# A change to a kernel

A Trainium2 kernel in raw Bass. Each change is traced through the code before it is run; then its result is given, and at the end why.

## The inputs

From the reference program:

~~~python
D_MODEL = 1024
BATCH = 1
SEQ = 512
DEPTH = 2
DEC_BATCH = 8
DEC_SEQ = 8
PAST_LEN = 2048
PAGE_SIZE = 128
N_HEADS = 16
HEAD_DIM = D_MODEL // N_HEADS
KV_HEADS = 2
GROUP = N_HEADS // KV_HEADS
IDX_HEADS = 8
IDX_DIM = 64
TOPK_MAX = 256
WINDOW = 128
N_BUCKETS = 32
MAX_DISTANCE = 128
D_FF = 2688
RMS_EPS = 1e-6
Q_BLOCK = 128
N_A_LAYERS = (DEPTH + 1) // 2
N_B_LAYERS = DEPTH // 2
QW = N_HEADS * HEAD_DIM
KVW = KV_HEADS * HEAD_DIM
A_SPLITS = (QW, QW + KVW, QW + 2 * KVW, QW + 2 * KVW + IDX_HEADS * IDX_DIM,
            QW + 2 * KVW + IDX_HEADS * IDX_DIM + IDX_DIM)
A_IN = A_SPLITS[-1] + IDX_HEADS
B_SPLITS = (QW, QW + KVW)
B_IN = QW + 2 * KVW
NEG = float(np.finfo(np.float32).min)
kernel_name = 'hybrid_dsa_swa_macaron_step'
_drawn_inputs = setup_inputs
def setup_inputs(seed: int = 0) -> dict:
    key = jax.random.key(seed)
    ks = jax.random.split(key, 18)
    n_pages = PAST_LEN // PAGE_SIZE
    n_pool = (5 * DEC_BATCH * n_pages) // 4
    def nrm(k, shape, scale=1.0):
        return jax.random.normal(k, shape, jnp.float32) * scale
    page_table = jax.random.permutation(ks[5], n_pool)[:DEC_BATCH * n_pages].reshape(DEC_BATCH, n_pages).astype(jnp.int32)
    return {
        'x_prompt': nrm(ks[0], (BATCH, SEQ, D_MODEL)),
        'x_sample': nrm(ks[1], (DEC_BATCH, DEC_SEQ, D_MODEL)),
        'cache_kv': nrm(ks[2], (N_A_LAYERS, n_pool, PAGE_SIZE, 2, KV_HEADS, HEAD_DIM)),
        'cache_idx': nrm(ks[3], (N_A_LAYERS, n_pool, PAGE_SIZE, IDX_DIM)),
        'state_win_kv': nrm(ks[4], (N_B_LAYERS, DEC_BATCH, WINDOW, 2, KV_HEADS, HEAD_DIM)),
        'page_table': page_table,
        'rel_bias': nrm(ks[6], (N_BUCKETS, N_HEADS), 0.5),
        'ffn_norm': 1.0 + nrm(ks[7], (DEPTH, 2, D_MODEL), 0.1),
        'ffn_w_gate': nrm(ks[8], (DEPTH, 2, D_MODEL, D_FF), D_MODEL ** -0.5),
        'ffn_w_up': nrm(ks[9], (DEPTH, 2, D_MODEL, D_FF), D_MODEL ** -0.5),
        'ffn_w_down': nrm(ks[10], (DEPTH, 2, D_FF, D_MODEL), D_FF ** -0.5),
        'mix_norm': 1.0 + nrm(ks[11], (DEPTH, D_MODEL), 0.1),
        'a_w_in': nrm(ks[12], (N_A_LAYERS, D_MODEL, A_IN), D_MODEL ** -0.5),
        'a_w_out': nrm(ks[13], (N_A_LAYERS, QW, D_MODEL), QW ** -0.5),
        'b_w_in': nrm(ks[14], (N_B_LAYERS, D_MODEL, B_IN), D_MODEL ** -0.5),
        'b_w_out': nrm(ks[15], (N_B_LAYERS, QW, D_MODEL), QW ** -0.5),
        'b_sinks': nrm(ks[16], (N_B_LAYERS, N_HEADS)),
        'final_norm': 1.0 + nrm(ks[17], (D_MODEL,), 0.1),
    }
def setup_inputs(seed=0):
    import zlib
    import numpy as np
    out = dict(_drawn_inputs(seed))
    spreads = {}
    factors = {'b_sinks': 5.248}
    for name, (base, spread) in spreads.items():
        noise = np.random.default_rng([zlib.crc32(name.encode()), seed]).standard_normal(out[name].shape)
        drawn = base * np.exp(spread * noise) if base else spread * noise
        out[name] = jnp.asarray(drawn.astype(out[name].dtype))
    for name, factor in factors.items():
        out[name] = (out[name] * factor).astype(out[name].dtype)
    return out
~~~

## The kernel

This version passes the check below. Parts that the changes do not touch are left out, as marked.

~~~python
import math
from contextlib import ExitStack
import concourse.bass as bass
import numpy as np
from concourse import mybir
F32 = mybir.dt.float32
F32R = mybir.dt.float32r
BF16 = mybir.dt.bfloat16
ALU = mybir.AluOpType
ACT = mybir.ActivationFunctionType
AX = mybir.AxisListType.X
P = 128
D = 1024
ND = D // P
SEQ = 512
NQT = SEQ // P
NB, NT = 8, 8
NS = NB * NT
TOK = SEQ + NS
# ... lines 20 to 23 left out
HEADS, HD, KVH = 16, 64, 2
GRP = HEADS // KVH
# ... lines 26 to 30 left out
NEAR = P + NT
TOPK_P = min(256, SEQ // 4)
TOPK_S = min(256, KEYS // 4)
QW, KVW = HEADS * HD, KVH * HD
# ... lines 35 to 38 left out
NBUCK, MAXD = 32, 128
# ... lines 40 to 54 left out
class Steps:
    def __init__(self, eng, sem):
        self.eng, self.sem, self.n, self.i, self.per = eng, sem, 0, None, 0
    def mark(self, ins):
        ins.then_inc(self.sem, 1)
        self.n += 1
    def settle(self):
        self.eng.wait_ge(self.sem, self.n if self.i is None else self.i * self.per + self.n)
    def done(self, ins):
        self.mark(ins)
        self.settle()
# ... lines 66 to 70 left out
def mixer_memory(sb, L):
    m = {}
    def mb(c, name, shape, dt=F32):
        m[name] = sb(c, name + L, shape, dt)
    with ExitStack() as c:
# ... lines 76 to 90 left out
        if L == "A":
# ... lines 92 to 95 left out
            with ExitStack() as c2:
                mb(c2, "kv0", [P, NPG, 2 * KVW])
                mb(c2, "kv1", [P, NPG, 2 * KVW])
            with ExitStack() as c2:
                mb(c2, "scp", [P, NQT - 1, SEQ])
                mb(c2, "scp_pad", [P, NPG * 2 * KVW - (NQT - 1) * SEQ])
                mb(c2, "p", [P, 2, KVH, SEQ])
                mb(c2, "pt", [P, KVH, NQT, P])
                mb(c2, "otok", [P, GRP, KVH, HD])
            mb(c, "kvroom", [P, 2 * NPG * 2 * KVW])
            mb(c, "maskS", [NS, KEYS], BF16)
            mb(c, "selb", [NS, NB, P], BF16)
            mb(c, "qbd", [P, NB, P])
            with ExitStack() as c2:
                mb(c2, "kist", [P, 2, NPG, IDIM])
            with ExitStack() as c2:
                mb(c2, "qT", [P, GRP, TOK])
                with ExitStack() as c3:
                    mb(c3, "strip", [P, KVH, GRP, 2 * P])
                with ExitStack() as c3:
# ... lines 116 to 118 left out
                    mb(c3, "qiS", [P, NB, IH, NT])
                    mb(c3, "r", [P, 2, SEQ])
                    mb(c3, "kiw", [P, NTT, IDIM + IH])
                    mb(c3, "wis", [P, NQT, IH])
# ... lines 123 to 126 left out
                    mb(c3, "tailm", [NS, NT])
            with ExitStack() as c2:
                mb(c2, "KT", [P, 2, PAST])
                mb(c2, "ps", [P, KEYS])
                mb(c2, "pts", [P, NPG + 1, P])
                mb(c2, "os", [P, P])
        else:
            mb(c, "kv", [P, NB, 2 * KVW])
            mb(c, "qbd", [P, NB, P])
            mb(c, "wm", [P, P])
            mb(c, "wmS", [P, NEAR])
            mb(c, "qT", [P, GRP, TOK])
            mb(c, "strip", [P, KVH, GRP, 2 * P])
            mb(c, "vT", [P, TOK])
# ... lines 141 to 150 stand in the diff
    ctx = ExitStack()
    with ctx:
        def sb(c, name, shape, dt=F32):
            return c.enter_context(nc.sbuf_tensor(name, shape, dt))
        def sem(name):
            return ctx.enter_context(nc.semaphore(name))
        X = sb(ctx, "X", [P, ND, TOK])
        XH = sb(ctx, "XH", [P, ND, TOK], F32R)
        XL = sb(ctx, "XL", [P, ND, TOK], F32R)
# ... lines 160 to 164 left out
        ident = sb(ctx, "ident", [P, P])
# ... lines 166 to 181 left out
        psum = ctx.enter_context(nc.psum_tensor("psum", [P, 8, SEQ], F32))
        bank = [psum[:, k, :] for k in range(8)]
# ... lines 184 to 196 left out
                                                 sem("g_out"))
        identb_in, kscr_in = sem("identb_in"), sem("kscr_in")
        fin_x, fin_ps, fin_sb = sem("fin_x"), sem("fin_ps"), sem("fin_sb")
        kiw_out, kv_out, y_out = sem("kiw_out"), sem("kv_out"), sem("y_out")
        carried = sem("carried")
        dve_step, act_step = sem("dve_step"), sem("act_step")
        MS = {L: {k: sem(k + L) for k in (
            "mix_in", "strip_in", "kiw_ps", "kiw_sb", "rep_ps", "wbl_set", "qis_set", "kist_in0", "kist_in1",
            "kict_ps", "kic_set", "dots_ps", "r_set", "r_usedS", "r_usedP", "s_evac", "kvt_ps", "kvt_sb",
            "vnew_ps", "vnew_sb", "qbd_set", "pmask_set", "maskS_set", "selb_in", "strip_set", "qk_ps", "nm_set", "p_set", "pt_ps",
            "pt_evac", "pv_ps", "es_in", "es_set", "o_evac", "ot_ps", "ot_evac", "kv_in0", "kv_in1", "ktS_ps",
            "ktS_evac", "qkS_ps", "nmS_set", "psS_set", "ptS_ps", "ptS_evac", "pvS_ps", "esS_in", "esS_set",
            "osS_set", "otS_ps", "otS_evac", "cm_used")} for L in "AB"}
        def used(n):
            return n + 1 + RING
        def over(name):
            n = dict(ffn=GU_CHUNKS + DN_CHUNKS, inA=A_CHUNKS, inB=B_CHUNKS, out=ND)
            return used(at[name][0] + n[name if name in n else name[:3]] - 1)
        def gh_base(name):
            return NF * int(name[3]) + 1
        norm_of = {0: 0, 1: 4, 2: 1, 3: 2, 4: 5, 5: 3}
        STAT = PS[3]
        def halves(ap):
# ... lines 220 to 226 left out
        def _(sp):
            def chunk(n, i, per, parts):
                s = n % RING
                sp.wait_ge(w_split, n + 1 + per * i)
                for dst, src in parts(WST[s]):
                    sp.dma_start(dst, src).then_inc(stage_in[s], 16)
            def cols(w, c0, width=P):
                v = w.rearrange("(b p) n -> p b n", p=P)
                def parts(st):
                    d = st[:, 0:ND * width].rearrange("p (b c) -> p b c", b=ND)
                    return [(d[h * 64:h * 64 + 64], v[h * 64:h * 64 + 64, :, bass.ds(c0, width)]) for h in range(2)]
                return parts
            def cols_of_group(w, g):
                v = w.rearrange("(b p) n -> p b n", p=P)
                def parts(st):
                    d = st[:, :].rearrange("p (b n c) -> p b n c", b=ND, n=KVH)
                    return [(d[:, :, n], v[:, :, (n * GRP + g) * HD:(n * GRP + g + 1) * HD]) for n in range(KVH)]
# ... lines 244 to 291 left out
            def kv_pages(b):
                ms = MS["A"]
                if b == 0:
                    sp.wait_ge(ms["pmask_set"], NQT - 1)
                elif b == 1:
                    sp.wait_ge(ms["ot_evac"], 2 * NQT)
                else:
                    sp.wait_ge(ms["pvS_ps"], b - 1)
# ... lines 300 to 327 left out
        def _(pool):
# ... lines 329 to 333 left out
            def split(n, i, per, width):
# ... lines 335 to 342 left out
                nc.gpsimd.tensor_tensor(WSP[s][:, 1, 0:width], WST[s][:, 0:width],
                                        WSP[s][:, 0, 0:width].bitcast(F32), ALU.subtract).then_inc(w_split, 1)
# ... lines 345 to 368 left out
        def _(pe):
            mm = nc.tensor.matmul
# ... lines 371 to 426 left out
                    nc.tensor.transpose(bk[0:w, 0:P], m["kT"][:, t * P:t * P + w], ident[:, :])
# ... lines 428 to 437 left out
            def prompt_attention(L, m, ms, aend):
# ... lines 439 to 460 left out
                for u, (i, g) in enumerate(units):
                    k0, nk = key_range(L, i)
                    if g == 0 and i > 0:
                        pe.wait_ge(ms["ot_evac"], 2 * i)
# ... lines 465 to 491 left out
            def sample_attention(L, m, ms):
                npg, ktg, ptg, ring = sample_shape(L)
                LG = sample_logits
                pe.wait_ge(ms["ot_evac"], 2 * NQT)
                pe.wait_ge(ms["qbd_set"], 1)
# ... lines 497 to 499 left out
                def bank_of(kind, b, k):
                    at_ = ring.index((kind, b, k))
                    if at_ > 1:
                        kind0, b0, k0 = ring[at_ - 2]
                        if kind0 == "kt":
                            pe.wait_ge(ms["ktS_evac"], b0 * len(ktg) + k0 + 1)
                        else:
                            pe.wait_ge(ms["ptS_evac"], b0 * len(ptg) + k0 + 1)
                    return bank[5 + at_ % 2]
                def keys(b):
                    if L == "A":
                        pe.wait_ge(ms[f"kv_in{b % 2}"], 16 * NPG * (b // 2 + 1))
                    else:
                        pe.wait_ge(ms["kv_in0"], 16)
                    for k, pages in enumerate(ktg):
                        bk = bank_of("kt", b, k)
                        for c, j in enumerate(pages):
                            src = m[f"kv{b % 2}"][:, j, 0:KVW] if L == "A" else m["kv"][:, b, 0:KVW]
                            ins = nc.tensor.transpose(bk[:, c * P:(c + 1) * P], src, ident[:, :])
                        ins.then_inc(ms["ktS_ps"], 1)
                def logits(b):
                    pe.wait_ge(ms["ktS_evac"], len(ktg) * (b + 1))
                    if b:
                        pe.wait_ge(ms["psS_set"], b)
                    q = m["qbd"][:, b, :]
                    for c in range(0, npg * PAGE, SEQ):
                        w = min(SEQ, npg * PAGE - c)
                        if L == "A":
                            mm(LG[:, c:c + w], m["selb"][:, b, :], m["maskS"][:, c:c + w], start=True, stop=False)
                        mm(LG[:, c:c + w], q, m["KT"][:, b % 2, c:c + w], start=L == "B", stop=True)
                    c = npg * PAGE
                    if L == "A":
                        mm(LG[:, c:c + NT], m["selb"][:, b, :], m["maskS"][:, c:c + NT], start=True, stop=False)
                    mm(LG[:, c:c + NT], q, m["kT"][:, SEQ + b * NT:SEQ + (b + 1) * NT], start=L == "B", stop=True)\
                        .then_inc(ms["qkS_ps"], 1)
                def weights_transposed(b):
                    pe.wait_ge(ms["psS_set"], b + 1)
                    for k, tiles in enumerate(ptg):
                        bk = bank_of("pt", b, k)
                        for c, j in enumerate(tiles):
                            w = P if j < npg else NT
                            ins = nc.tensor.transpose(bk[0:w, c * P:(c + 1) * P], m["ps"][:, j * P:j * P + w],
                                                      ident[:, :])
                        ins.then_inc(ms["ptS_ps"], 1)
                def values(b):
                    pe.wait_ge(ms["ptS_evac"], len(ptg) * (b + 1))
                    if b:
                        pe.wait_ge(ms["otS_evac"], b)
                    for j in range(npg):
                        v = m[f"kv{b % 2}"][:, j, KVW:2 * KVW] if L == "A" else m["kv"][:, b, KVW:2 * KVW]
                        mm(bank[7][:, 0:P], m["pts"][:, j, :], v, start=j == 0, stop=False)
                    mm(bank[7][:, 0:P], m["pts"][0:NT, npg, :], m["vnew"][:, b, :], start=False, stop=True)\
                        .then_inc(ms["pvS_ps"], 1)
                keys(0)
                logits(0)
                keys(1)
                for b in range(NB):
                    weights_transposed(b)
                    values(b)
                    if b + 1 < NB:
                        logits(b + 1)
                    pe.wait_ge(ms["osS_set"], b + 1)
                    nc.tensor.transpose(bank[7][:, P:2 * P], m["os"][:, :], ident[:, :]).then_inc(ms["otS_ps"], 1)
# ... lines 563 to 568 stand in the diff
                pe.wait_ge(ms["wbl_set"], 1)
                pe.wait_ge(ms["kic_set"], 2 * NB)
                pe.wait_ge(acc_evac, a0 + 3 + RING)
                groups = [(e, q) for q in range(2) for e in range(2)] + [None]
                todo = [(k, gr, j) for k, gr in enumerate(groups) for j in range(NB // 2)]
                def dots(u, k, gr, j):
                    if u > 1:
                        pe.wait_ge(ms["r_set"], u - 1)
                    else:
                        pe.wait_ge(ms["kic_set"], 2 * NB)
                    for bb in range(2):
                        b = 2 * j + bb
                        e = gr[0] if gr else 0
                        h = slice(e * IDIM, (e + 1) * IDIM)
                        w = SEQ if gr else NT
                        keys = m["kic"][h, b, 4 * gr[1]:4 * gr[1] + 4, :] if gr else \
                            m["kiT"][h, SEQ + b * NT:SEQ + (b + 1) * NT]
                        ins = mm(bank[6 + u % 2][bb * 64:(bb + 1) * 64, 0:w], m["qiS"][h, b, :, :], keys,
                                 start=True, stop=True)
                    ins.then_inc(ms["dots_ps"], 1)
                def weigh(u, k, gr, j):
                    w = SEQ if gr else NT
# ... lines 591 to 593 left out
                    ins = mm(bank[4 + k % 2][0:NS, 0:w], m["wbl"][:, j, :], m["r"][:, u % 2, 0:w],
                             start=j == 0, stop=j == NB // 2 - 1)
                    ins.then_inc(ms["r_usedS"], 1)
                for u, (k, gr, j) in enumerate(todo):
# ... lines 598 to 602 left out
                for i in range(1, NQT):
                    for h in range(IH):
                        pe.wait_ge(ms["r_set"], u - 1)
                        s = slice(h % 2 * IDIM, (h % 2 + 1) * IDIM)
                        mm(bank[6 + u % 2][:, 0:(i + 1) * P], m["qiT"][s, h // 2, i * P:(i + 1) * P],
# ... lines 608 to 612 left out
            nc.tensor.transpose(bank[6][:, 0:7 * ND], grows[:, :], ident[0:7 * ND, 0:7 * ND]).then_inc(gain_ps, 1)
            mm(bank[7][0:HEADS, 0:GW], tabx[:, :], coef[:, :], start=True, stop=True).then_inc(g_ps, 1)
# ... lines 615 to 629 left out
            for c in range(1 + IH // 2):
                project(n0 + c, a0 + c, None, 0, IDIM + IH if c == 0 else P)
                if c:
                    for b in (2 * c - 2, 2 * c - 1):
                        pe.wait_ge(ms[f"kist_in{b % 2}"], 16 * (b // 2 + 1))
                        for h in range(2):
                            if b:
                                pe.wait_ge(ms["kic_set"], 2 * b - 1 + h)
                            for k in range(4):
                                ins = nc.tensor.transpose(
                                    bank[6 + h][:, k * P:(k + 1) * P],
                                    m["kist"][:, b % 2, 8 * h + 2 * k:8 * h + 2 * k + 2, :], ident[:, :])
                            ins.then_inc(ms["kict_ps"], 1)
            pe.wait_ge(ms["kic_set"], 2 * NB)
            for t in range(NTT):
                w = min(P, TOK - t * P)
                nc.tensor.transpose(bank[6][0:w, t * 72:t * 72 + IDIM], m["kiT"][0:IDIM, t * P:t * P + w],
                                    ident[0:IDIM, 0:IDIM])
                ins = nc.tensor.transpose(bank[6][0:w, t * 72 + IDIM:(t + 1) * 72],
                                          sq[IDIM:IDIM + IH, t * P:t * P + w], ident[IDIM:IDIM + IH, IDIM:IDIM + IH])
            ins.then_inc(ms["kiw_ps"], 1)
            pe.wait_ge(ms["mix_in"], 16 * N_MIX["A"])
            mm(bank[7][:, 0:NS], m["rep"][IDIM:IDIM + IH, :], sq[IDIM:IDIM + IH, SEQ:TOK], start=True, stop=True)\
# ... lines 653 to 664 left out
            sample_attention("A", m, ms)
# ... lines 666 to 668 left out
            m, ms = mixers["B"], MS["B"]
            n0, a0, e = at["inB"]
            pe.wait_ge(xl_done, 8 * e)
            statistics(e - 1)
            pe.wait_ge(rstd_done, e)
            for c in range(3):
                project(n0 + c, a0 + c, None, 0, P)
            mixer_new_rows(m, ms, a0 + c, 6)
            for c in range(c + 1, B_CHUNKS):
# ... lines 678 to 684 stand in the diff
            statistics(6)
            for t in range(NTT):
                w = min(P, TOK - t * P)
                for h in range(2):
                    k = 2 * t + h
                    pe.wait_ge(fin_x, 4 * h + 4)
                    if k > 2:
                        pe.wait_ge(fin_sb, k - 2)
                    for c in range(4):
                        ins = nc.tensor.transpose(PS[k % 3][0:w, 0, c * P:(c + 1) * P], X[:, 4 * h + c, t * P:t * P + w],
                                                  ident[:, :])
                    ins.then_inc(fin_ps, 1)
        @block.scalar
        def _(act):
            fn = nc.scalar.activation
            steps = Steps(act, act_step)
            def update(e, deferred=False):
                def high(d):
                    fn(XH[:, d, :], X[:, d, :], ACT.Copy, scale=gain(norm_of[e], d)).then_inc(xh_done, 1)
                for d in range(ND):
# ... lines 705 to 707 left out
                    fn(sq[:, :], X[:, d, :], ACT.Square).then_inc(sq_done, 1)
                    if e in norm_of and not deferred:
                        high(d)
                if deferred:
                    act.wait_ge(w_used, over({2: "outA", 5: "outB"}[e]))
                    for d in range(ND):
                        high(d)
            def root(e):
                act.wait_ge(var_done, e + 1)
                fn(rstd[:, :], rstd[:, :], ACT.Sqrt).then_inc(sd_done, 1)
            def ffn(name):
                n0, a0, e = at[name]
                root(e - 1)
                with act.Fori(0, NF // RING) as i:
                    for j in range(RING):
                        act.wait_ge(acc_evac, RING + a0 + 2 * j + 1 + 2 * RING * i)
                        fn(gs[:, j % 2, :], gs[:, j % 2, :], ACT.Silu).then_inc(silu_done, 1)
            def copy_rows(m, ms, L):
                for t in range(NTT):
                    w = min(P, TOK - t * P)
                    act.wait_ge(ms["kvt_ps"], t + 1)
                    fn(m["kvtok"][0:w, t, :], bank[6 + t % 2][0:w, 0:2 * KVW], ACT.Copy).then_inc(ms["kvt_sb"], 1)
# ... lines 730 to 744 left out
            def prompt_attention(L, m, ms):
                units = [(i, g) for i in range(NQT) for g in range(GRP)]
                def exps(u):
# ... lines 748 to 752 left out
                    for n in range(KVH):
                        fn(m["p"][:, u % 2, n, 0:nk], PS[u % 2][:, n, 0:nk], ACT.Exp,
                           bias=m["nm"][:, i, n, g:g + 1], accum_out=m["rs"][:, i, n, g:g + 1])\
                            .then_inc(ms["p_set"], 1)
                exps(0)
                for u, (i, g) in enumerate(units):
# ... lines 759 to 761 left out
                    for n in range(KVH):
# ... lines 763 to 765 left out
                        fn(m["pt"][:, n, 0:nk // P, :].rearrange("p a b -> p (a b)"), bank[4 + n][:, 0:nk], ACT.Copy)\
                            .then_inc(ms["pt_evac"], 1)
                    if L == "B" and g == GRP - 1:
                        act.wait_ge(ms["es_in"], i + 1)
                        fn(m["es"][:, :, :], m["es"][:, :, :], ACT.Exp).then_inc(ms["es_set"], 1)
            def sample_attention(L, m, ms):
                npg, ktg, ptg, ring = sample_shape(L)
                def keys(b):
                    for k, pages in enumerate(ktg):
                        act.wait_ge(ms["ktS_ps"], b * len(ktg) + k + 1)
                        if b > 1:
                            act.wait_ge(ms["qkS_ps"], b - 1)
                        w = len(pages) * P
                        fn(m["KT"][:, b % 2, pages[0] * P:pages[0] * P + w],
                           bank[5 + ring.index(("kt", b, k)) % 2][:, 0:w], ACT.Copy).then_inc(ms["ktS_evac"], 1)
                keys(0)
                keys(1)
                for b in range(NB):
                    act.wait_ge(ms["nmS_set"], b + 1)
                    if b:
                        act.wait_ge(ms["ptS_ps"], len(ptg) * b)
                    fn(m["ps"][:, 0:npg * PAGE + NT], sample_logits[:, 0:npg * PAGE + NT], ACT.Exp,
                       bias=m["nmS"][:, b:b + 1], accum_out=m["rsS"][:, b:b + 1]).then_inc(ms["psS_set"], 1)
                    if L == "B":
                        fn(m["esS"][:, b:b + 1], m["nsinkS"][:, :], ACT.Exp, scale=-1.0,
# ... lines 791 to 796 stand in the diff
                    "(d p) -> d p", p=P)), (tabx[0:NBUCK, :], io["rel_bias"]), (coef[:, :], io["c_coef"])):
                act.dma_start(dst, src).then_inc(const_in, 16)
            for t in range(NTT):
                src = io["x_prompt"][0, t * P:(t + 1) * P, :] if t < NQT else \
                    io["x_sample"].rearrange("b t d -> (b t) d")
                act.dma_start(xtok[0:src.shape[0], t, :], src).then_inc(x_in, 16)
            act.wait_ge(gain_ps, 1)
            fn(gains[:, :], bank[6][:, 0:7 * ND], ACT.Copy).then_inc(gain_set, 1)
            act.wait_ge(g_ps, 1)
            fn(gvec[:, :], bank[7][0:HEADS, 0:GW], ACT.Copy).then_inc(g_set, 1)
            act.wait_ge(g_set, 1)
            act.dma_start(bass.AP(tensor=gscr, offset=0, ap=[[GW, HEADS], [SKEW + 1, P], [1, GW]]),
                          gvec[:, :].unsqueeze(1).to_broadcast([HEADS, P, GW])).then_inc(g_out, 16)
# ... lines 810 to 822 left out
            for b in range(NB):
                for h in range(2):
                    act.wait_ge(ms["kict_ps"], 2 * b + h + 1)
                    fn(m["kic"][:, b, 4 * h:4 * h + 4, :].rearrange("p a b -> p (a b)"), bank[6 + h][:, :], ACT.Copy)\
# ... lines 827 to 829 left out
            fn(m["kiw"][:, 0:NQT, :].rearrange("p a b -> p (a b)"), bank[6][:, 0:NQT * kw], ACT.Copy)
            fn(m["kiw"][0:NS, NQT, :], bank[6][0:NS, NQT * kw:NTT * kw], ACT.Copy).then_inc(ms["kiw_sb"], 1)
            act.wait_ge(ms["kiw_sb"], 1)
            act.dma_start(io["new_idx_prompt"][0, 0].rearrange("(t p) d -> p t d", p=P),
                          m["kiw"][:, 0:NQT, 0:IDIM]).then_inc(kiw_out, 16)
            act.dma_start(io["new_idx_sample"][0].rearrange("b t d -> (b t) d"), m["kiw"][0:NS, NQT, 0:IDIM])\
                .then_inc(kiw_out, 16)
            nS = 5 * NB // 2
            for u in range(nS + (NQT - 1) * IH):
# ... lines 839 to 843 left out
                w = (NT if u >= nS - NB // 2 else SEQ) if u < nS else ((u - nS) // IH + 2) * P
                fn(m["r"][:, u % 2, 0:w], bank[6 + u % 2][:, 0:w], ACT.Relu, scale=IDIM ** -0.5)\
                    .then_inc(ms["r_set"], 1)
            copy_rows(m, ms, "A")
            act.dma_start(io["new_kv_prompt"][0, 0].rearrange("(t p) s n d -> p t (s n d)", p=P),
                          m["kvtok"][:, 0:NQT, :]).then_inc(kv_out, 16)
            act.dma_start(io["new_kv_sample"][0].rearrange("b t s n d -> (b t) (s n d)"), m["kvtok"][0:NS, NQT, :])\
                .then_inc(kv_out, 16)
            act.wait_ge(ms["r_usedP"], (NQT - 1) * IH)
            act.wait_ge(ms["cm_used"], NQT - 1)
# ... lines 854 to 856 left out
            sample_attention("A", m, ms)
# ... lines 858 to 863 left out
            m, ms = mixers["B"], MS["B"]
            act.wait_ge(w_used, over("ffn2"))
            act.wait_ge(gh_ready, gh_base("ffn3"))
            act.dma_start(m["kv"][:, :, :], io["state_win_kv"][0].rearrange("b k s n d -> k b (s n d)"))\
                .then_inc(ms["kv_in0"], 16)
            act.dma_start(io["new_win_sample"][0, :, 0:P - NT].rearrange("b k s n d -> b (k s n d)"),
                          io["state_win_kv"][0, :, NT:P].rearrange("b k s n d -> b (k s n d)")).then_inc(kv_out, 16)
            sinks, last = io["b_sinks"][0], io["rel_bias"][NBUCK - 1]
            for dst, src in ((m["wm"][:, :], io["c_wmask"]), (m["wmS"][:, :], io["c_wmaskS"])):
                act.dma_start(dst, src).then_inc(ms["mix_in"], 16)
            with nc.allow_non_contiguous_dma(reason="16 numbers, spread over the rows of the heads"):
                for row, wide, tall in ((sinks, m["nsink"], m["nsinkS"][:, :]), (last, m["es"], m["esS"][:, 0:1])):
                    act.dma_start(wide.rearrange("p n g -> p (n g)"),
                                  bass.AP(tensor=row.tensor, offset=row.offset, ap=[[0, P], [1, HEADS]]))\
                        .then_inc(ms["mix_in"], 16)
                    act.dma_start(tall, bass.AP(tensor=row.tensor, offset=row.offset,
                                                ap=[[1, HEADS], [0, NT], [1, 1]])).then_inc(ms["mix_in"], 16)
            root(4)
            copy_rows(m, ms, "B")
            attention_loads(m, ms)
            act.dma_start(io["new_win_prompt"][0, 0].rearrange("k s n d -> k (s n d)"), m["kvtok"][:, NQT - 1, :])\
                .then_inc(kv_out, 16)
# ... lines 886 to 892 stand in the diff
            update(6)
            root(6)
            for t in range(NTT):
                w = min(P, TOK - t * P)
                for h in range(2):
                    k = 2 * t + h
                    act.wait_ge(fin_ps, k + 1)
                    fn(xtok[0:w, t, h * SEQ:(h + 1) * SEQ], PS[k % 3][0:w, 0, :], ACT.Copy).then_inc(fin_sb, 1)
                act.wait_ge(fin_sb, 2 * t + 2)
                dst = io["y_prompt"][0, t * P:(t + 1) * P, :] if t < NQT else \
# ... lines 903 to 906 left out
        def _(dve):
            tt, stt, ts = nc.vector.tensor_tensor, nc.vector.scalar_tensor_tensor, nc.vector.tensor_scalar
            steps = Steps(dve, dve_step)
            def update(e, scale=1.0, aend=0, used_at=None, deferred=False):
                def low(d):
                    dve.wait_ge(xh_done, 8 * e + d + 1)
                    stt(XL[:, d, :], X[:, d, :], gain(norm_of[e], d), XH[:, d, :].bitcast(F32), ALU.mult, ALU.subtract)\
                        .then_inc(xl_done, 1)
                def rest(d):
# ... lines 916 to 918 left out
                    else:
                        dve.wait_ge(ssum_done, 8 * e + d)
                        tt(ssum[:, :], ssum[:, :], sq[:, :], ALU.add).then_inc(ssum_done, 1)
                    if e in norm_of and not deferred:
                        low(d)
                for d in range(ND):
                    if e == 0:
                        dve.wait_ge(xt_done, d + 1)
                        nc.vector.tensor_copy(X[:, d, 0:SEQ], PS[d % RING][:, 0, :])
                        nc.vector.tensor_copy(X[:, d, SEQ:TOK], PS[d % RING][:, 1, 0:NS]).then_inc(x_upd, 1)
                    else:
                        dve.wait_ge(w_used, used_at(d))
                        stt(halves(X[:, d, :]), acc(aend + d % 2), scale, halves(X[:, d, :]), ALU.mult, ALU.add)\
                            .then_inc(x_upd, 1)
                    rest(d)
                if deferred:
                    for d in range(ND):
                        low(d)
            def rms(e):
                dve.wait_ge(stat_done, e + 1)
                ts(halves(rstd[:, :]), STAT[:, :, 0:HALF], 1.0 / D, EPS, ALU.mult, ALU.add).then_inc(var_done, 1)
                dve.wait_ge(sd_done, e + 1)
                nc.vector.reciprocal(rstd[:, :], rstd[:, :]).then_inc(rstd_done, 1)
                dve.wait_ge(rstd_done, e + 1)
            def ffn(name):
                n0, a0, e = at[name]
                rms(e - 1)
                with dve.Fori(0, NF // RING) as i:
                    steps.loop(i, 2 * RING)
                    for j in range(RING):
# ... lines 949 to 952 left out
                        tt(halves(g), acc(a), halves(rstd[:, :]), ALU.mult).then_inc(acc_evac, 1)
                        dve.wait_ge(w_used, used(n + 1) + k)
                        dve.wait_ge(gh_ready, gh_base(name) + j + RING * i)
                        tt(halves(us[:, :]), acc(a + 1), halves(rstd[:, :]), ALU.mult).then_inc(acc_evac, 1)
# ... lines 957 to 961 left out
                        tt(GL[:, f, :].rearrange("p a t -> p (a t)"), us[:, :],
                           GH[:, f, :].rearrange("p a t -> p (a t)").bitcast(F32), ALU.subtract).then_inc(gh_ready, 1)
# ... lines 964 to 966 left out
            def project(n, a, outs):
                dve.wait_ge(w_used, used(n))
                for k, (rows, dst, factor) in enumerate(outs):
                    src, r = acc(a)[rows], halves(rstd[rows, :])
# ... lines 971 to 975 left out
            def block_diagonal(m, ms, aend):
# ... lines 977 to 982 left out
                ins.then_inc(ms["qbd_set"], 1)
            def select(scores, mask, done):
                ts(mask, scores, TAKEN / 2, MASK, ALU.is_gt, ALU.mult).then_inc(done, 1)
# ... lines 986 to 990 left out
            def prompt_attention(L, m, ms, between, after):
                units = [(i, g) for i in range(NQT) for g in range(GRP)]
                def finish(i):
                    dve.wait_ge(ms["p_set"], 2 * GRP * (i + 1))
# ... lines 995 to 999 left out
                    dve.wait_ge(ms["pv_ps"], 2 * GRP * (i + 1))
# ... lines 1001 to 1004 left out
                    for h in range(2):
                        dve.wait_ge(ms["ot_ps"], 2 * i + h + 1)
                        s = (slice(0, P), slice(4 * h, 4 * h + 4), slice(i * P, (i + 1) * P))
                        src = bank[4 + h].rearrange("p (g t) -> p g t", g=4)
                        steps.done(nc.vector.tensor_copy(XH[s], src))
                        tt(XL[s], src, XH[s].bitcast(F32), ALU.subtract).then_inc(ms["ot_evac"], 1)
                for u, (i, g) in enumerate(units):
# ... lines 1012 to 1018 left out
                    nm = m["nm"][:, i, :, g]
# ... lines 1020 to 1024 left out
                    if L == "B" and g == GRP - 1:
# ... lines 1026 to 1028 left out
                        tt(m["es"][:, :, :], m["nm"][:, i], m["nsink"][:, :, :], ALU.subtract).then_inc(ms["es_in"], 1)
# ... lines 1030 to 1033 left out
            def sample_attention(L, m, ms):
# ... lines 1035 to 1037 left out
                def maxima(b):
                    dve.wait_ge(ms["qkS_ps"], b + 1)
                    steps.done(tt(LG[:, nk - NEAR:nk], LG[:, nk - NEAR:nk], m["biasS"][:, :], ALU.add))
                    nm = m["nmS"][:, b:b + 1]
                    ins = nc.vector.tensor_reduce(nm, LG[:, 0:nk], AX, ALU.max, negate=True)
                    if L == "B":
                        steps.done(ins)
                        ins = tt(nm, nm, m["nsinkS"][:, :], ALU.min)
                    ins.then_inc(ms["nmS_set"], 1)
                maxima(0)
                for b in range(NB):
                    if b:
                        dve.wait_ge(ms["pvS_ps"], b)
                    for k, tiles in enumerate(ptg):
                        dve.wait_ge(ms["ptS_ps"], b * len(ptg) + k + 1)
                        bk = bank[5 + ring.index(("pt", b, k)) % 2]
                        full = [j for j in tiles if j < npg]
                        if full:
                            ins = nc.vector.tensor_copy(m["pts"][:, full[0]:full[-1] + 1, :],
                                                        bk[:, 0:len(full) * P].rearrange("p (a b) -> p a b", b=P))
                        if len(full) < len(tiles):
                            c = len(full) * P
                            ins = nc.vector.tensor_copy(m["pts"][0:NT, npg, :], bk[0:NT, c:c + P])
                        ins.then_inc(ms["ptS_evac"], 1)
                    rs, ri = m["rsS"][:, b:b + 1], m["riS"][:, b:b + 1]
                    if L == "B":
                        dve.wait_ge(ms["esS_set"], b + 1)
                        steps.done(tt(rs, rs, m["esS"][:, b:b + 1], ALU.add))
                    steps.done(nc.vector.reciprocal(ri, rs))
                    dve.wait_ge(ms["pvS_ps"], b + 1)
                    ts(m["os"][:, :], bank[7][:, 0:P], ri, None, ALU.mult).then_inc(ms["osS_set"], 1)
                    if b + 1 < NB:
                        maxima(b + 1)
                    dve.wait_ge(ms["otS_ps"], b + 1)
                    part = []
                    for n in range(KVH):
                        h = slice(n * HD, (n + 1) * HD)
                        part.append((bank[7][h, P + n * HD:P + (n + 1) * HD].rearrange("p (g t) -> p g t", g=GRP),
                                     (h, slice(0, GRP), slice(SEQ + b * NT, SEQ + (b + 1) * NT))))
                    for src, s in part:
                        steps.mark(nc.vector.tensor_copy(XH[s], src))
                    steps.settle()
# ... lines 1080 to 1085 stand in the diff
            update(0)
            ffn("ffn0")
            m, ms = mixers["A"], MS["A"]
            n0, a0, e = at["inA"]
            rms(e - 1)
            lo, hi, both = slice(0, IDIM), slice(IDIM, 2 * IDIM), slice(0, P)
            wi = slice(IDIM, IDIM + IH)
            project(n0, a0, [(lo, m["kiT"][lo, :], 1.0), (lo, m["kiT"][hi, :], 1.0), (wi, sq[wi, :], 1.0)])
# ... lines 1094 to 1096 left out
            for src in range(2):
                for dst in range(2):
                    s, d = slice(src * 64, src * 64 + 64), slice(dst * 64, dst * 64 + 64)
                    for c in range(IH // 2):
                        ins = nc.vector.tensor_copy(m["qiS"][d, :, 2 * c + src, :],
                                                    m["qiT"][s, c, SEQ:TOK].rearrange("p (b t) -> p b t", b=NB))
# ... lines 1103 to 1105 left out
            for j in range(NB // 2):
                ins = tt(m["wbl"][:, j, :], bank[7][:, 0:NS], m["pairm"][:, j, :], ALU.mult)
            ins.then_inc(ms["wbl_set"], 1)
            dve.wait_ge(ms["kiw_sb"], 1)
            steps.done(ts(m["wis"][:, :, :], m["kiw"][:, 0:NQT, IDIM:IDIM + IH], IH ** -0.5, None, ALU.mult))
            scs = m["scs"]
            pages = scs[:, 0:PAST].rearrange("s (r e c) -> s r e c", e=2, c=PAGE)
            for k in range(5):
                dve.wait_ge(ms["r_usedS"], (k + 1) * NB // 2)
                bk = bank[4 + k % 2]
# ... lines 1116 to 1118 left out
                else:
                    tt(scs[:, PAST:KEYS], bk[0:NS, 0:NT], m["tailm"][:, :], ALU.add).then_inc(ms["s_evac"], 1)
            k = 0
            for i in range(1, NQT):
                s = m["scp"][:, i - 1, 0:(i + 1) * P]
                for h in range(IH):
                    dve.wait_ge(ms["r_set"], 5 * NB // 2 + k + 1)
                    r, w = m["r"][:, k % 2, 0:(i + 1) * P], m["wis"][:, i, h:h + 1]
                    if h == 0:
                        ins = ts(s, r, w, None, ALU.mult)
# ... lines 1129 to 1137 left out
            dve.wait_ge(ms["cm_used"], NQT - 1)
# ... lines 1139 to 1143 left out
            for g in range(GRP):
                project(n0 + c + 2 + g, a0 + c + 2 + g, [(both, m["qT"][:, g, :], HD ** -0.5)])
# ... lines 1146 to 1148 left out
            def prompt_top(i):
                if i == 0:
                    dve.wait_ge(ms["strip_in"], 16 * (1 + HEADS))
                if i + 1 < NQT:
                    s = m["scp"][:, i, 0:(i + 2) * P]
                    with dve.Fori(0, TOPK_P // 8) as k:
                        steps.loop(k, 2)
                        top8(s, m["mx8"][:, :])
                    steps.end(TOPK_P // 8)
# ... lines 1158 to 1164 left out
            assert TOPK_S // 8 - rounds <= NQT * GRP
            prompt_attention("A", m, ms, prompt_top, sample_top)
            sample_attention("A", m, ms)
# ... lines 1168 to 1171 left out
            m, ms = mixers["B"], MS["B"]
            n0, a0, e = at["inB"]
            rms(e - 1)
            project(n0, a0, [(both, m["kT"][:, :], 1.0)])
            project(n0 + 1, a0 + 1, [(both, m["vT"][:, :], 1.0)])
            for g in range(GRP):
                project(n0 + 2 + g, a0 + 2 + g, [(both, m["qT"][:, g, :], HD ** -0.5)])
            block_diagonal(m, ms, a0 + B_CHUNKS)
            dve.wait_ge(ms["mix_in"], 16 * N_MIX["B"])
            dve.wait_ge(ms["strip_in"], 16 * (1 + HEADS))
            steps.mark(tt(m["nsink"][:, :, :], m["es"][:, :, :], m["nsink"][:, :, :], ALU.subtract))
            steps.mark(tt(m["nsinkS"][:, :], m["esS"][:, 0:1], m["nsinkS"][:, :], ALU.subtract))
            steps.mark(tt(m["biasS"][:, :], m["biasS"][:, :], m["wmS"][:, :], ALU.add))
            for n in range(KVH):
                far = m["strip"][:, n, :, 0:P]
# ... lines 1187 to 1199 stand in the diff
def sample_shape(L):
    npg = NPG if L == "A" else 1
    ktg = [list(range(npg))[k:k + 4] for k in range(0, npg, 4)]
    ptg = [list(range(npg + 1))[k:k + 4] for k in range(0, npg + 1, 4)]
    ring = [("kt", b, k) for b in range(2) for k in range(len(ktg))]
    for b in range(NB):
        ring += [("pt", b, k) for k in range(len(ptg))]
        if b + 2 < NB:
            ring += [("kt", b + 2, k) for k in range(len(ktg))]
    return npg, ktg, ptg, ring
def constants():
    p, c = np.arange(P)[:, None], np.arange(P)[None, :]
    coef = np.zeros((NBUCK + 1, GW), np.float32)
    half = NBUCK // 2
    for m in range(GW):
# ... lines 1215 to 1218 left out
        log = np.log(np.float32(max(n, 1)) / np.float32(half)) / np.float32(math.log(MAXD / half))
        bucket = n if n < half else min(half + int(log * np.float32(NBUCK - half)), NBUCK - 1)
# ... lines 1221 to 1225 left out
    for bb in range(2):
        for h in range(IH):
            for t in range(NT):
                row = bb * 64 + h * NT + t
                rep[IDIM + h, row] = 1.0
                for j in range(NB // 2):
                    pairm[row, j, (2 * j + bb) * NT + t] = np.float32(IH ** -0.5)
    for b in range(NB):
        for row in range(P):
            selb[b * NT + row % NT, b, row] = 1.0
    ns = np.arange(NS)[:, None]
    return {
# ... lines 1238 to 1241 left out
        "c_tailm": np.where(np.arange(NT)[None, :] > ns % NT, MASK, 0.0).astype(np.float32),
# ... lines 1243 to 1250 left out
def kernel(**inputs):
# ... lines 1252 to 1257 left out
    for name, a in given.items():
        arrays[f"in_{name}"] = a
        io[name] = nc.dram_tensor(f"in_{name}", a.shape, mybir.dt.from_np(a.dtype), kind="ExternalInput").ap()
    for name, shape in _OUTS:
        io[name] = nc.dram_tensor(f"out_{name}", shape, F32, kind="ExternalOutput").ap()
# ... lines 1263 to 1265 left out
~~~

## The check

Each version is built for the chip and then run in the instruction-level simulator with its race detector on. The run must end, and the outputs must be finite and agree with the reference within bounds. A version can fail by a data race, a semaphore race, a deadlock, NaN or inf, wrong values, a read of memory that it has not written, or a refusal by the build. The simulator fills memory that was never written with NaN and refuses most reads of bytes that still belong to an earlier tile. The race detector takes semaphore waits and drains, with what follows from them, as order. Queue order serves between TensorE's matmuls and transposes, except in the row-tile case below; on another engine it does not order a compute instruction's write after an earlier compute instruction's read, whatever the distance. It also counts as data races, when nothing orders them, two engines on one PSUM bank and 32-partition quadrant, reads included; two matmuls from different row tiles of one tiling mode into one bank and quadrant; and two Pool instructions in which different Q7 cores both read or both write the same 16 partitions, the cores being counted from each operand's start partition. A wait on an engine's compute instruction covers its earlier compute instructions. Most reads of SBUF or PSUM bytes last written under another tensor's name are refused, padding included.

## Change 1, to the kernel above

~~~diff
--- before.py
+++ after.py
@@ -141,10 +141,11 @@
             mb(c, "p", [P, 2, KVH, SEQ])
             mb(c, "pt", [P, KVH, NQT, P])
             mb(c, "otok", [P, GRP, KVH, HD])
-            mb(c, "KT", [P, 2, P])
-            mb(c, "ps", [P, NEAR])
-            mb(c, "pts", [P, 2, P])
-            mb(c, "os", [P, P])
+            mb(c, "KT", [P, NB, P])
+            mb(c, "ps", [P, NB, NEAR])
+            mb(c, "pts", [P, NB, P])
+            mb(c, "ptsn", [NT, NB, P])
+            mb(c, "os", [P, NB, P])
     return m
 def bass_hybrid_step(nc, io):
     at = layout()
@@ -563,6 +564,46 @@
                     if b + 2 < NB:
                         keys(b + 2)
                 pe.wait_ge(ms["otS_evac"], NB)
+            def window_sample_attention(m, ms):
+                pe.wait_ge(ms["ot_evac"], 2 * NQT)
+                pe.wait_ge(ms["qbd_set"], 1)
+                pe.wait_ge(ms["kv_in0"], 16)
+                for b in range(NB):
+                    ins = nc.tensor.transpose(bank[3 + b // HALF_B][:, b % HALF_B * P:(b % HALF_B + 1) * P],
+                                              m["kv"][:, b, 0:KVW], ident[:, :])
+                    if b % HALF_B == HALF_B - 1:
+                        ins.then_inc(ms["ktS_ps"], 1)
+                for k, group in enumerate(LOGIT_GROUPS):
+                    pe.wait_ge(ms["ktS_evac"], group[-1] // HALF_B + 1)
+                    for c, b in enumerate(group):
+                        q, c0 = m["qbd"][:, b, :], c * NEAR
+                        mm(bank[k][:, c0:c0 + P], q, m["KT"][:, b, :], start=True, stop=True)
+                        ins = mm(bank[k][:, c0 + P:c0 + NEAR], q, m["kT"][:, SEQ + b * NT:SEQ + (b + 1) * NT],
+                                 start=True, stop=True)
+                    ins.then_inc(ms["qkS_ps"], 1)
+                for half in range(2):
+                    for c in range(HALF_B):
+                        b = half * HALF_B + c
+                        pe.wait_ge(ms["psS_set"], b + 1)
+                        at_ = slice(c * P, (c + 1) * P)
+                        nc.tensor.transpose(bank[5 + half][:, at_], m["ps"][:, b, 0:P], ident[:, :])
+                        ins = nc.tensor.transpose(bank[(7, 3)[half]][0:NT, at_], m["ps"][:, b, P:NEAR], ident[:, :])
+                    ins.then_inc(ms["ptS_ps"], 1)
+                for half in range(2):
+                    pe.wait_ge(ms["ptS_evac"], 2 * half + 2)
+                    for c in range(HALF_B):
+                        b = half * HALF_B + c
+                        out = bank[(4, 0)[half]][:, c * P:(c + 1) * P]
+                        mm(out, m["pts"][:, b, :], m["kv"][:, b, KVW:2 * KVW], start=True, stop=False)
+                        ins = mm(out, m["ptsn"][:, b, :], m["vnew"][:, b, :], start=False, stop=True)
+                    ins.then_inc(ms["pvS_ps"], 1)
+                for half in range(2):
+                    pe.wait_ge(ms["osS_set"], half + 1)
+                    for c in range(HALF_B):
+                        ins = nc.tensor.transpose(bank[1 + half][:, c * P:(c + 1) * P],
+                                                  m["os"][:, half * HALF_B + c, :], ident[:, :])
+                    ins.then_inc(ms["otS_ps"], 1)
+                pe.wait_ge(ms["otS_evac"], 2)
             def indexer(m, ms, a0):
                 u = 0
                 pe.wait_ge(ms["qis_set"], 1)
@@ -678,7 +719,7 @@
                 project(n0 + c, a0 + c, None, 0, P)
             aend = a0 + B_CHUNKS
             prompt_attention("B", m, ms, aend)
-            sample_attention("B", m, ms)
+            window_sample_attention(m, ms)
             project_out("outB", aend)
             ffn("ffn3")
             pe.wait_ge(x_upd, 8 * 7)
@@ -791,6 +832,22 @@
                            bias=m["nmS"][:, b:b + 1]).then_inc(ms["esS_set"], 1)
                     if b + 2 < NB:
                         keys(b + 2)
+            def window_sample_attention(m, ms):
+                for half in range(2):
+                    act.wait_ge(ms["ktS_ps"], half + 1)
+                    fn(m["KT"][:, half * HALF_B:(half + 1) * HALF_B, :].rearrange("p b k -> p (b k)"),
+                       bank[3 + half][:, :], ACT.Copy).then_inc(ms["ktS_evac"], 1)
+                for k, group in enumerate(LOGIT_GROUPS):
+                    act.wait_ge(ms["nmS_set"], k + 1)
+                    for c, b in enumerate(group):
+                        fn(m["ps"][:, b, :], bank[k][:, c * NEAR:(c + 1) * NEAR], ACT.Exp,
+                           bias=m["nmS"][:, b:b + 1], accum_out=m["rsS"][:, b:b + 1]).then_inc(ms["psS_set"], 1)
+                act.wait_ge(ms["esS_in"], 1)
+                fn(m["esS"][:, :], m["esS"][:, :], ACT.Exp).then_inc(ms["esS_set"], 1)
+                for half in range(2):
+                    act.wait_ge(ms["ptS_ps"], half + 1)
+                    fn(m["ptsn"][:, half * HALF_B:(half + 1) * HALF_B, :].rearrange("p b k -> p (b k)"),
+                       bank[(7, 3)[half]][0:NT, :], ACT.Copy).then_inc(ms["ptS_evac"], 1)
             for dst, src in ((ident[:, :], io["c_ident"]), (grows[0:4 * ND, :], io["ffn_norm"].rearrange(
                     "l s (d p) -> (l s d) p", p=P)), (grows[4 * ND:6 * ND, :], io["mix_norm"].rearrange(
                     "l (d p) -> (l d) p", p=P)), (grows[6 * ND:7 * ND, :], io["final_norm"].rearrange(
@@ -886,7 +943,7 @@
             act.dma_start(io["new_win_sample"][0, :, P - NT:P].rearrange("b k s n d -> b k (s n d)"),
                           m["kvtok"][0:NS, NQT, :]).then_inc(kv_out, 16)
             prompt_attention("B", m, ms)
-            sample_attention("B", m, ms)
+            window_sample_attention(m, ms)
             act.wait_ge(kv_out, 16 * 5)
             update(5, deferred=True)
             ffn("ffn3")
@@ -1080,6 +1137,46 @@
                     for src, s in part:
                         ins = tt(XL[s], src, XH[s].bitcast(F32), ALU.subtract)
                     ins.then_inc(ms["otS_evac"], 1)
+            def window_sample_attention(m, ms):
+                for k, group in enumerate(LOGIT_GROUPS):
+                    dve.wait_ge(ms["qkS_ps"], k + 1)
+                    n = len(group)
+                    lg = bank[k][:, 0:n * NEAR].rearrange("p (b x) -> p b x", b=n)
+                    steps.done(tt(lg, lg, m["biasS"][:, :].unsqueeze(1).to_broadcast([P, n, NEAR]), ALU.add))
+                    nm = m["nmS"][:, group[0]:group[0] + n]
+                    steps.done(nc.vector.tensor_reduce(nm, lg, AX, ALU.max, negate=True))
+                    tt(nm, nm, m["nsinkS"][:, :].to_broadcast([P, n]), ALU.min).then_inc(ms["nmS_set"], 1)
+                dve.wait_ge(ms["nmS_set"], len(LOGIT_GROUPS))
+                tt(m["esS"][:, :], m["nmS"][:, :], m["nsinkS"][:, :].to_broadcast([P, NB]), ALU.subtract)\
+                    .then_inc(ms["esS_in"], 1)
+                for half in range(2):
+                    dve.wait_ge(ms["ptS_ps"], half + 1)
+                    nc.vector.tensor_copy(m["pts"][:, half * HALF_B:(half + 1) * HALF_B, :].rearrange(
+                        "p b k -> p (b k)"), bank[5 + half][:, :]).then_inc(ms["ptS_evac"], 1)
+                dve.wait_ge(ms["esS_set"], 1)
+                steps.done(tt(m["rsS"][:, :], m["rsS"][:, :], m["esS"][:, :], ALU.add))
+                steps.done(nc.vector.reciprocal(m["riS"][:, :], m["rsS"][:, :]))
+                for half in range(2):
+                    dve.wait_ge(ms["pvS_ps"], half + 1)
+                    of = slice(half * HALF_B, (half + 1) * HALF_B)
+                    tt(m["os"][:, of, :], bank[(4, 0)[half]].rearrange("p (b d) -> p b d", b=HALF_B),
+                       m["riS"][:, of].unsqueeze(2).to_broadcast([P, HALF_B, P]), ALU.mult).then_inc(ms["osS_set"], 1)
+                for half in range(2):
+                    dve.wait_ge(ms["otS_ps"], half + 1)
+                    part = []
+                    for n in range(KVH):
+                        h = slice(n * HD, (n + 1) * HD)
+                        src = bank[1 + half][h, :].rearrange("p (b c) -> p b c", b=HALF_B)[:, :, n * HD:(n + 1) * HD]
+                        t0 = SEQ + half * HALF_B * NT
+                        high, low = (Z[h, 0:GRP, t0:t0 + HALF_B * NT].rearrange("p g (b t) -> p g b t", b=HALF_B)
+                                     for Z in (XH, XL))
+                        part.append((src.rearrange("p b (g t) -> p g b t", g=GRP), high, low))
+                    for src, high, low in part:
+                        steps.mark(nc.vector.tensor_copy(high, src))
+                    steps.settle()
+                    for src, high, low in part:
+                        ins = tt(low, src, high.bitcast(F32), ALU.subtract)
+                    ins.then_inc(ms["otS_evac"], 1)
             nc.vector.memset(tabx[NBUCK:NBUCK + 1, :], MASK)
             nc.vector.memset(ones[:, :], 1.0).then_inc(ones_set, 1)
             dve.wait_ge(gain_set, 1)
@@ -1187,13 +1284,15 @@
                 steps.mark(tt(far, far, m["wm"][:, :].unsqueeze(1).to_broadcast([P, GRP, P]), ALU.add))
             steps.settle()
             prompt_attention("B", m, ms, lambda i: None, lambda u: None)
-            sample_attention("B", m, ms)
+            window_sample_attention(m, ms)
             n1, _, e = at["outB"]
             update(e, 1.0, a0 + B_CHUNKS, lambda d: used(n1 + d), deferred=True)
             ffn("ffn3")
             rms(6)
             for d in range(ND):
                 stt(X[:, d, :], X[:, d, :], gain(6, d), rstd[:, :], ALU.mult, ALU.mult).then_inc(fin_x, 1)
+HALF_B = NB // 2
+LOGIT_GROUPS = [list(range(NB))[k:k + 3] for k in range(0, NB, 3)]
 def key_range(L, i):
     first = 0 if L == "A" else max(0, i - 1) * P
     return first, (i + 1) * P - first
~~~

### Trace

1. Hunks, in the diff's order.
   - `mixer_memory`, layer B: `KT` becomes [P, 8, 128], `ps` [P, 8, 136], `pts` [P, 8, 128], `os` [P, 8, 128]; `ptsn` [8, 8, 128] is new.
   - PE: new `window_sample_attention`. Banks 3 and 4 take key transposes, 0 to 2 logits, 5, 6, 7 and 3 weight transposes, 4 and 0 values, 1 and 2 output transposes.
   - The call sites on PE, ACT and DVE switch for B.
   - ACT: evacuates `KT`, runs the exps, one `esS` exp, and copies `ptsn` with `ptS_evac`.
   - DVE: grouped maxima, `esS_in`, `pts` copies with `ptS_evac`, `os`, then `XH`/`XL`.
   - Globals `HALF_B` = 4 and `LOGIT_GROUPS` = [0,1,2], [3,4,5], [6,7].

2. Space. Per partition the growth is KT 3072, ps 3808, pts 3072, ptsn 4096 and os 3584, in all 17632 B. The printed B buffers then sum to about 87.6 KB. Layer A's printed ones already pass 77 KB, with several of its buffers unprinted. The base total lies in lines left out, so the sum cannot be formed. The globals stand below the builder function but are read only when it is called.

3. Key transposes. Does bank 3 or 4 still have a reader? PE begins with `pe.wait_ge(ms["ot_evac"], 2 * NQT)`. That DVE increment follows `pv_ps`, which follows the ACT exps that last read PS[1], and DVE's own reads of banks 4 and 5 precede it. `ktS_ps` rises at b=3 and b=7. ACT half 0 waits 1 and reads bank 3 while PE may write bank 4; half 1 waits 2. Different banks, so no collision.

4. Logits. Group 0 waits `ktS_evac` 2//4+1 = 1, group 1 waits 5//4+1 = 2, group 2 waits 2. Columns end at 3*136 = 408, below 512. Each matmul opens and closes alone with `start=True, stop=True`, so clearing the bank's bits costs no partial sum. DVE group k waits `qkS_ps` k+1 while PE is on bank k+1.

5. Maxima. `tt(lg, lg, biasS broadcast)` has one PSUM input and one SBUF input. The reduce gives [P, n]; the min with `nsinkS` broadcast matches the old [P,1] form. Each hop is settled through `steps.done`. For `esS`, `dve.wait_ge(ms["nmS_set"], 3)` precedes the subtract. exp(nm − nsink) equals the old `scale=-1.0, bias=nmS` form. The earlier reader of `esS[:, 0:1]` was marked and settled before `prompt_attention`.

6. Exps. ACT waits `nmS_set` k+1, so DVE has finished with bank k; it writes `ps[:, b, :]` (136 wide) and `rsS` column b. `psS_set` goes 1 to 8. DVE adds to `rsS` after `esS_set` 1, an ACT instruction issued after all eight exps, so it covers them.

7. Weight transposes. Half 0, b=0..3: full part to bank 5, tail [8 x 128] to bank 7. Half 1, b=4..7: banks 6 and 3. Is bank 3 free? PE waited `ktS_evac` 2, which covers ACT's bank-3 read. Banks 5 to 7 were last read by DVE before `ot_evac`, as far as the printed lines show. `ptS_ps` becomes 1 after half 0 and 2 after half 1; no wait for evacuation stands between the halves.

8. Evacuations. DVE runs half 0 (waits `ptS_ps` 1) then half 1 (waits 2), each ending in `.then_inc(ms["ptS_evac"], 1)`. ACT does the same for `ptsn`, with the same semaphore. PE then runs `pe.wait_ge(ms["ptS_evac"], 2 * half + 2)`.
   - At half 0 the wait is for 2, meant as DVE half 0 plus ACT half 0.
   - Does something keep half 1's increments back until PE passes that wait? PE has already issued both `ptS_ps` increments before it, so DVE half 1 is freed independently of `values`.
   - Does ACT half 0 precede DVE half 1? DVE half 1 waits only on `ptS_ps` 2, a PE event after `psS_set` 8. ACT's `ptsn` copies come after the last exp and the `esS` exp. Nothing orders ACT half 0 against DVE half 1, in either direction.
   - So the value 2 can come from DVE's two, ACT's two, or one of each. With DVE's two, PE runs `mm(out, m["ptsn"][:, 0, :], ...)` with `ptsn` unwritten by ACT half 0; with ACT's two, it reads `pts` too early.
   - At half 1 the wait for 4 needs all four increments and is sound.
   - Was the old use the same? In the printed lines `ptS_evac` was raised by DVE alone, in order. The two-engine use is new.

9. Can another wait stand in for it? Between the transposes and `values` PE has only this one. `psS_set` 8 was passed earlier and covers the exps, which precede the `ptsn` copies. Nothing closes the gap; the wait at 2 is ambiguous on the synchronisation graph whatever the timing.

10. Remaining places.
    - Values: bank 4 was last read by ACT's KT half 1 (`ktS_evac` 2), bank 0 by the group 0 exps (`psS_set` 8). Each pair closes its accumulation before the next `start=True` clears the bank's bits. `ptsn` has 8 rows, matching `vnew`; ACT writes all of them from bank rows 0 to 7.
    - `os`: `riS` broadcast is in SBUF, the other input in PSUM. `pvS_ps` 1 and 2 come from PE alone.
    - Output transposes go to banks 1 and 2, whose exps PE has seen. DVE's `src` as p g b t is 64 x 8 x 4 x 8, matching `high`; three free dimensions fit the three 3-D patterns that the Trainium skill, in its page on DVE scalar operands and state, gives for the tensor-tensor layout.
    - `otS_evac` rises twice and PE waits 2.

11. Weighing. The arithmetic and the bank reuse hold. The fault is `ptS_evac`, raised by ACT and DVE with no order between ACT's first copy and DVE's second, against PE's wait for 2. It is present on every schedule as an ambiguous wait; an actual early read of `ptsn` or `pts` occurs only on some, so a reported data race is the second candidate. The forecast is a semaphore race at the first `values` half.

Verdict before the run: it fails with a semaphore race (chance of passing: 6 in 100).

### Result

The version failed with a semaphore race.

~~~text
SemaphoreRace: DVE (I-13794) increments semaphore 234:ptS_evacB from 2 to 3 and is not ordered after PE (I-9598)'s wait for it >= 2, which can be met by Activation (I-11997) (incremented it to 2) and also by this update: on hardware the wait may pass after either.
~~~

## Trying a fix

Step 8 found this fault: DVE (I-13794) is the second `pts` copy, raising `ptS_evacB` from 2 to 3, Activation (I-11997) is a `ptsn` copy, and PE (I-9598) is the wait at half 0. The repair must give each engine its own count; `psS_set` is raised by ACT alone.

~~~diff
--- before.py
+++ after.py
@@ -591,5 +591,6 @@
                     ins.then_inc(ms["ptS_ps"], 1)
                 for half in range(2):
-                    pe.wait_ge(ms["ptS_evac"], 2 * half + 2)
+                    pe.wait_ge(ms["ptS_evac"], half + 1)
+                    pe.wait_ge(ms["psS_set"], NB + half + 1)
                     for c in range(HALF_B):
                         b = half * HALF_B + c
@@ -848,5 +849,5 @@
                     act.wait_ge(ms["ptS_ps"], half + 1)
                     fn(m["ptsn"][:, half * HALF_B:(half + 1) * HALF_B, :].rearrange("p b k -> p (b k)"),
-                       bank[(7, 3)[half]][0:NT, :], ACT.Copy).then_inc(ms["ptS_evac"], 1)
+                       bank[(7, 3)[half]][0:NT, :], ACT.Copy).then_inc(ms["psS_set"], 1)
             for dst, src in ((ident[:, :], io["c_ident"]), (grows[0:4 * ND, :], io["ffn_norm"].rearrange(
                     "l s (d p) -> (l s d) p", p=P)), (grows[4 * ND:6 * ND, :], io["mix_norm"].rearrange(
~~~

DVE alone now takes `ptS_evac` to 1 and 2. ACT takes `psS_set` from 8 to 9 and 10, in order after the exps, so PE's waits for 1 to 8 keep their meaning and `values` waits for 9 and 10. No semaphore or buffer is added. No cycle appears: the ACT copies need `ptS_ps`, whose last wait is for 8. The main risk is a second fault in the new bank reuse or views, hidden by the first; the printed waits cover those. Chance of passing: 88 in 100.

The patched version passed the check.

The run confirms that splitting the two counts cures the fault in the simulator; the patched version was not run on a chip. No copy or overlap of the change is given up, though `psS_set` now counts `ptsn` copies as well as exps. "DVE (I-13794) is the second `pts` copy" is not settled: it is the first if both ACT copies came earlier. "The repair must give each engine its own count" was too strict: ordering the uncounted increments after PE's wait, or after the increments that it counts, would also meet the rule. "The printed waits cover those" was a guess: waits say nothing of views, and step 7's bank readers rest partly on left-out lines.

## Why change 1 failed

The deciding rule is the detector's, for a wait for at least a count: an increment that it did not count, and that can meet it in place of one counted, must be ordered after the wait or after the increments counted. Before the change, the order of DVE's own copies supplied that.

A chip could be harmed too (not run): the Trainium skill's architecture page says the engines run in parallel and synchronise only through semaphores, so a matmul could read `ptsn` before ACT has written it.

The trace in hindsight. Steps 8 and 9 decided it, and they hold. Step 2's unformed space total, step 3's `PS[1]` reader and step 7's last reader of banks 6 and 7 rested on left-out lines. The passing run of the patched version settles for the simulator that the space, the bank reuse and the three-free-dimension operands of step 10 are accepted. Step 11's data race is the same missing order, and the patched version does not have it.

To carry over. When the work that one wait covers is divided between two engines, check whether both raise one semaphore. If one engine's next increment is ordered neither after the wait nor after the increments that the wait is meant to count, and can meet the wait in place of one of these, a summed threshold does not prove that each engine has finished.
